# A change to a kernel

A Trainium2 kernel in raw Bass. Each change is traced through the code before it is run; then its result is given, and at the end why.

## The inputs

From the reference program:

~~~python
D_MODEL = 1024
BATCH = 1
SEQ = 1024
DEPTH = 1
MEM_LEN = 256
EPS = 1e-6
SB_HEADS = 16
SB_HEAD_DIM = 64
SB_WIDTH = SB_HEADS * SB_HEAD_DIM
SB_BLOCK = 128
SSD_EXPAND = 2
SSD_INNER = SSD_EXPAND * D_MODEL
SSD_HEAD_DIM = 64
SSD_HEADS = SSD_INNER // SSD_HEAD_DIM
SSD_GROUPS = 4
SSD_HEADS_PER_GROUP = SSD_HEADS // SSD_GROUPS
SSD_STATE = 128
SSD_CONV = 4
SSD_CHUNK = 128
SSD_CONV_DIM = SSD_INNER + 2 * SSD_GROUPS * SSD_STATE
MEM_HEADS = 4
MEM_HEAD_DIM = 256
MEM_WIDTH = MEM_HEADS * MEM_HEAD_DIM
N_BRANCHES = 3
D_FF = 4 * D_MODEL
IN_SIZES = (3 * SB_WIDTH, SSD_INNER, SSD_CONV_DIM, SSD_HEADS, MEM_WIDTH, N_BRANCHES * D_MODEL)
D_IN_PROJ = int(sum(IN_SIZES))
SPLIT_POINTS = tuple(int(v) for v in np.cumsum(IN_SIZES)[:-1])
kernel_name = "hybrid_gated_stickbreak_ssd_memxattn_block"
_drawn_inputs = setup_inputs
def setup_inputs(seed: int = 0) -> dict:
    key = jax.random.key(seed)
    ks = jax.random.split(key, 24)
    nrm = jax.random.normal
    f32 = jnp.float32
    def gain(k, n):
        return 1.0 + 0.05 * nrm(k, (DEPTH, n), f32)
    dt0 = jnp.exp(jax.random.uniform(ks[6], (DEPTH, SSD_HEADS), f32, minval=np.log(1e-3), maxval=np.log(1e-1)))
    dt_bias = dt0 + jnp.log(-jnp.expm1(-dt0))
    return {
        "x": nrm(ks[0], (BATCH, SEQ, D_MODEL), f32),
        "mem": nrm(ks[1], (BATCH, MEM_LEN, D_MODEL), f32),
        "norm_mix_pre": gain(ks[2], D_MODEL),
        "w_in": nrm(ks[3], (DEPTH, D_MODEL, D_IN_PROJ), f32) * D_MODEL ** -0.5,
        "conv_w": nrm(ks[4], (DEPTH, SSD_CONV, SSD_CONV_DIM), f32) * SSD_CONV ** -0.5,
        "conv_b": 0.02 * nrm(ks[5], (DEPTH, SSD_CONV_DIM), f32),
        "dt_bias": dt_bias,
        "a_log": jnp.log(jax.random.uniform(ks[7], (DEPTH, SSD_HEADS), f32, minval=1.0, maxval=16.0)),
        "d_skip": 1.0 + 0.1 * nrm(ks[8], (DEPTH, SSD_HEADS), f32),
        "ssd_norm": gain(ks[9], SSD_INNER),
        "norm_mem": gain(ks[10], D_MODEL),
        "w_mem_kv": nrm(ks[11], (DEPTH, D_MODEL, 2 * MEM_WIDTH), f32) * D_MODEL ** -0.5,
        "w_sb_out": nrm(ks[12], (DEPTH, SB_WIDTH, D_MODEL), f32) * SB_WIDTH ** -0.5,
        "w_ssd_out": nrm(ks[13], (DEPTH, SSD_INNER, D_MODEL), f32) * SSD_INNER ** -0.5,
        "w_mem_out": nrm(ks[14], (DEPTH, MEM_WIDTH, D_MODEL), f32) * MEM_WIDTH ** -0.5,
        "w_o": nrm(ks[15], (DEPTH, D_MODEL, D_MODEL), f32) * D_MODEL ** -0.5,
        "norm_mix_post": gain(ks[16], D_MODEL),
        "norm_mlp_pre": gain(ks[17], D_MODEL),
        "w_up": nrm(ks[18], (DEPTH, D_MODEL, D_FF), f32) * D_MODEL ** -0.5,
        "w_down": nrm(ks[19], (DEPTH, D_FF, D_MODEL), f32) * D_FF ** -0.5,
        "norm_mlp_post": gain(ks[20], D_MODEL),
    }
def setup_inputs(seed=0):
    import zlib
    import numpy as np
    out = dict(_drawn_inputs(seed))
    spreads = {}
    factors = {'conv_b': 16.615, 'norm_mem': 8.0, 'd_skip': 7.632, 'ssd_norm': 8.0}
    for name, (base, spread) in spreads.items():
        noise = np.random.default_rng([zlib.crc32(name.encode()), seed]).standard_normal(out[name].shape)
        drawn = base * np.exp(spread * noise) if base else spread * noise
        out[name] = __import__('jax').numpy.asarray(drawn.astype(out[name].dtype))
    for name, factor in factors.items():
        out[name] = (out[name] * factor).astype(out[name].dtype)
    return out
~~~

## The kernel

This version passes the check below. Parts that the changes do not touch are left out, as marked.

~~~python
from contextlib import ExitStack, contextmanager
from dataclasses import dataclass
from typing import Any
import concourse.bass as bass
from concourse import mybir
F32 = mybir.dt.float32
F32R = mybir.dt.float32r
ALU = mybir.AluOpType
ACT = mybir.ActivationFunctionType
AX_X = mybir.AxisListType.X
P = 128
D = 1024
KB = D // P
S = 1024
TB = S // P
# ... lines 16 to 23 left out
MEM_SCALE = 256.0 ** -0.5
CONV = 4
HIDDEN = -2.0 ** 100
# ... lines 27 to 33 stand in the diff
    with nc.cleanup_on_exit(), ExitStack() as ctx:
        yield ctx
@dataclass
# ... lines 37 to 53 left out
class FrontSignals:
# ... lines 55 to 59 left out
    qk_outs: Any
# ... lines 61 to 66 left out
def split3(hi, lo):
    (ah, bh), (al, bl) = hi, lo
    return ((ah, bh), (ah, bl), (al, bh))
def norm_to_feature_major(nc, name, src, tokens, gain, xh, xl, consts):
    n_pairs = tokens // P // 2
    with stage(nc) as ctx:
        def sb(n, shape, dt=F32):
            return ctx.enter_context(nc.sbuf_tensor(f"{name}_{n}", shape, dt))
        def sem(n):
            return nc.alloc_semaphore(f"{name}_{n}")
# ... lines 77 to 87 left out
        hi_done = [sem(f"hi{s}") for s in range(2)]
# ... lines 89 to 98 left out
        def _(act):
            with act.Fori(0, n_pairs) as i:
                for s in range(2):
# ... lines 102 to 106 left out
                    nc.scalar.activation(root[:, s:s + 1], sums[:, s:s + 1], ACT.Sqrt, scale=1.0 / D,
                                         bias=consts["eps"][:]).then_inc(rooted, 1)
# ... lines 109 to 115 left out
        def _(dve):
            dve.wait_ge(gain_loaded, 16)
            with dve.Fori(0, n_pairs) as i:
                for s in range(2):
# ... lines 120 to 123 left out
                    nc.vector.tensor_scalar(u[:, s], x_tile[:, s], rstd[:, s:s + 1], None,
                                            ALU.mult).then_inc(normed[s], 1)
                for s in range(2):
                    dve.wait_ge(turned_done[s], i + 1)
                    dve.wait_ge(lo_done[s], i)
                    nc.vector.tensor_tensor(
                        scaled[:, s].rearrange("p (k t) -> p k t", k=KB),
                        turned[:, s].rearrange("p (k t) -> p k t", k=KB),
                        gains[:, :, None].broadcast_to([P, KB, P]), ALU.mult).then_inc(gained[s], 1)
                for s in range(2):
                    dve.wait_ge(hi_done[s], i + 1)
                    dve.wait_ge(gained[s], i + 1)
                    hi = xh[:, :, bass.ds(i * 256 + s * P, P)].bitcast(F32)
                    nc.vector.tensor_tensor(xl[:, :, bass.ds(i * 256 + s * P, P)],
                                            scaled[:, s].rearrange("p (k t) -> p k t", k=KB), hi,
# ... lines 139 to 149 left out
class Ring:
    def __init__(self, nc, name, consts, raw, hi, lo):
        self.ones = consts["one"]
        self.raw, self.hi, self.lo = raw, hi, lo
        s = [nc.alloc_semaphore(f"{name}_{n}{i}") for n in ("loaded", "hi", "split", "used")
# ... lines 155 to 159 left out
def round_weights(nc, pool, ring, i, s):
    pool.wait_ge(ring.loaded[s], i * 16 + 16)
    pool.wait_ge(ring.used[s], i)
    nc.gpsimd.tensor_tensor(ring.hi[:, s].rearrange("p k n -> p (k n)"), ring.raw[:, s],
                            ring.ones[:].broadcast_to([P, D]), ALU.mult).then_inc(ring.hi_done[s], 1)
def rest_of_weights(nc, pool, ring, i, s):
    flat = "p k n -> p (k n)"
    pool.wait_ge(ring.hi_done[s], i + 1)
    nc.gpsimd.tensor_tensor(ring.lo[:, s].rearrange(flat), ring.raw[:, s],
                            ring.hi[:, s].rearrange(flat).bitcast(F32), ALU.subtract).then_inc(ring.split[s], 1)
# ... lines 170 to 172 left out
def product(nc, ring, s, xh, xl, out, tokens):
    n = min(tokens, HALF)
    for h in range(tokens // n):
        for k in range(KB):
            for j, (w, x) in enumerate(split3((ring.hi, xh), (ring.lo, xl))):
# ... lines 178 to 180 left out
def front(nc, ctx, a, proj, qk, kv, decay, table, dt_out, kept, xh, xl, consts):
    def sem(n):
        return nc.alloc_semaphore(f"fr_{n}")
    TILES, N_KV, Q = TB + MB, 2 * KB, KB // 2
    RAW, SLOTS, BACK = 4, 2, 5
    S1, S2, S3, A22, S4 = range(BACK)
    FIRST_COLS, LAST_COLS = slice(0, HALF), slice(HALF, S)
    LOWER, UPPER = slice(0, Q), slice(Q, KB)
# ... lines 189 to 194 stand in the diff
    def layout(stack, view, dt):
        def sb(n, shape, dt):
            return stack.enter_context(nc.sbuf_tensor(f"fr_{view}{n}", shape, dt))
        return {"t2": sb("t2", [P, 2, Q, HALF], dt), "t3": sb("t3", [P, 2, Q, HALF], dt), "t4": sb("t4", [P, 2, Q, HALF], dt),
                "w": sb("w", [P, RAW, D], F32), "fh": sb("fh", [P, SLOTS, D], F32R), "fl": sb("fl", [P, SLOTS, D], F32R),
                "back": sb("back", [P, 2 * BACK, HALF], dt), "sums": sb("sums", [P, 2, S], dt),
                "tiles": sb("tiles", [P, 4, S], dt), "hi": sb("hi", [P, 2, S], dt), "p1": sb("p1", [P, 2, HALF], F32)}
    with ExitStack() as plain_view:
        plain = layout(plain_view, "f_", F32)
# ... lines 204 to 206 left out
    raw, fh, fl, hi_tiles = held["w"], held["fh"], held["fl"], held["hi"]
    tiles, tiles_low = plain["tiles"], held["tiles"]
    p1_kept = held["p1"]
    sums = [plain["sums"][:, x // 2, (x % 2) * HALF:(x % 2 + 1) * HALF] for x in range(4)]
    first_low = held["sums"]
    back_hi, back_lo = ([held["back"][:, 2 * x + y] for x in range(BACK)] for y in range(2))
    x_tile = plain["back"][:, 0:8].rearrange("p (s a) n -> p s (a n)", a=2)
    square = plain["back"][:, 8:10].rearrange("p a n -> p (a n)")
    third_hi, third_lo = (held["back"][:, x:x + 2].rearrange("p a n -> p (a n)") for x in (6, 8))
# ... lines 216 to 221 stand in the diff
    B12 = xh[:, LOWER, LAST_COLS], xl[:, LOWER, LAST_COLS]
    T2, T3, T4 = ((held[n][:, 0], held[n][:, 1]) for n in ("t2", "t3", "t4"))
    T1_raw, T2_raw, T3_raw, T4_raw = plain["t2"][:, 0], plain["t2"][:, 1], plain["t3"][:, 1], plain["t4"][:, 1]
    B11_raw, B21_raw = plain["t3"][:, 0], plain["t4"][:, 0]
    stats, gains, warm = small("stats", [P, 3, TILES]), small("gains", [P, 2, KB]), small("warm", [P, 1])
    wd, wdh, wdl = small("wd", [P, KB, 32]), small("wdh", [P, KB, 32], F32R), small("wdl", [P, KB, 32], F32R)
    bias_row, a_row = small("bias", [P, 32]), small("a", [P, 32])
# ... lines 229 to 249 left out
    first_hi, first_lo, first_stored = sem("firsthi"), sem("firstlo"), sem("firstst")
# ... lines 251 to 255 left out
    small_loaded, wd_hi, wd_split, dt_done = sem("small"), sem("wdhi"), sem("wdsplit"), sem("dtdone")
# ... lines 257 to 259 left out
    front_hi, front_split, summed_up = sem("fronthi"), sem("frontsplit"), sem("sums")
    back_done, back_split = [sem(f"backhi{n}") for n in range(BACK)], [sem(f"back{n}") for n in range(BACK)]
# ... lines 262 to 268 stand in the diff
    def by_block(flat):
        return flat.rearrange("p (k t) -> p k t", k=KB)
    def halves_of(i):
        if i < TB:
            return xh[:, :, columns(i)], xl[:, :, columns(i)]
# ... lines 274 to 279 stand in the diff
        return x[:, ::-1] if K0 <= b < Z0 else x
    def quarter_out(c, row, cols):
# ... lines 282 to 285 left out
    def stored_at(b):
        c = (b - 2) // 2
        return out_stored[2 * (c % 2) + b % 2], 16 * (c // 2 + 1)
# ... lines 289 to 296 left out
    def sync(sp, early_loads):
# ... lines 298 to 302 left out
        def load_item(n):
# ... lines 304 to 316 left out
            else:
                src = a["w_in"][BLOCK_PAIRS[(n - FIRST_PAIR_ITEM) // 2][n % 2]]
# ... lines 319 to 322 left out
        def store_first():
            for b in range(2):
                sp.wait_ge(first_hi, b + 1)
                sp.dma_start(qk[0, b], hi_tiles[:, b].bitcast(F32)).then_inc(first_stored, 16)
                sp.wait_ge(first_lo, b + 1)
                sp.dma_start(qk[1, b], first_low[:, b].bitcast(F32)).then_inc(first_stored, 16)
# ... lines 329 to 339 left out
        def store_pair(c):
            for row in range(2):
                b, x = BLOCK_PAIRS[c][row], 2 * (c % 2) + row
                if is_split(c):
                    sp.wait_ge(tile_hi, 2 * c + row + 1)
                    sp.dma_start(qk[0, b], hi_tiles[:, row].bitcast(F32)).then_inc(hi_stored[row], 16)
# ... lines 346 to 351 stand in the diff
        load_tile(0)
        for dst, src in ((gains[:, 0], a["norm_mix_pre"]), (gains[:, 1], a["norm_mem"])):
# ... lines 354 to 361 left out
        for dst, src in ((wd, a["w_dt"]), (bias_row, a["dt_bias"].broadcast_to([P, 32])),
                         (a_row, a["a_log"].broadcast_to([P, 32]))):
            sp.dma_start(dst[:], src).then_inc(small_loaded, 16)
# ... lines 365 to 389 left out
    def gpsimd(pool):
# ... lines 391 to 402 left out
        def weight_sums(c):
# ... lines 404 to 408 left out
            else:
                pool.wait_ge(first_stored, 64)
            nc.gpsimd.tensor_tensor(sums[0], quarter_of(c, 1, 0), quarter_of(c, 1, 1), ALU.add).then_inc(summed_up, 1)
# ... lines 412 to 424 left out
        pool.wait_ge(small_loaded, 48)
# ... lines 426 to 432 left out
        nc.gpsimd.tensor_tensor(T2_raw, T3_raw, B11_raw, ALU.add).then_inc(t_far, 1)
# ... lines 434 to 437 left out
    def tensor(pe):
# ... lines 439 to 476 left out
        def p1(c):
            pe.wait_ge(front_split, c + 1)
            if c >= 2:
                pe.wait_ge(c12_made, c - 1)
# ... lines 481 to 488 left out
        def p2(c):
            if c:
                pe.wait_ge(c22_made, c)
                pe.wait_ge(u4_made, c)
            product(2, c, front_factor(c, 1), B21)
        def p6(c):
            pe.wait_ge(back_split[S2], c + 1)
            if c:
                pe.wait_ge(c11_made, c)
# ... lines 498 to 515 left out
        def p3(c):
            pe.wait_ge(back_split[S4], c + 1)
            if c:
                pe.wait_ge(c21_made, c)
# ... lines 520 to 577 left out
    def scalar(act):
        def root_of(i):
# ... lines 580 to 583 left out
            nc.scalar.activation(stats[:, 1, i:i + 1], stats[:, 0, i:i + 1], ACT.Sqrt, scale=1.0 / D,
                                 bias=consts["eps"][:]).then_inc(rooted, 1)
# ... lines 586 to 648 left out
        def copy_p1(c):
            act.wait_ge(p_done[1], c + 1)
            if c >= 2:
                act.wait_ge(u2_made, c - 1)
                act.wait_ge(c11_made, c - 1)
            nc.scalar.activation(p1_kept[:, c % 2], bank(1, c), ACT.Copy).then_inc(p1_copied, 1)
        def hi_of_tile(c, row):
            if row:
                act.wait_ge(c22_made, c + 1)
                act.wait_ge(c21_made, c + 1)
            else:
                act.wait_ge(c11_made, c + 1)
                act.wait_ge(c12_made, c + 1)
            if c:
                act.wait_ge(hi_stored[row], 16 * c)
                act.wait_ge(tile_lo, 2 * (c - 1) + row + 1)
# ... lines 665 to 670 stand in the diff
                root_of(i)
            if i in (1, 3):
                act.wait_ge(w_loaded[i // 2], 16)
# ... lines 674 to 682 left out
        for m in range(N_KV):
# ... lines 684 to 688 left out
            if m == 6:
# ... lines 690 to 692 left out
                nc.scalar.activation(soft[:], soft[:], ACT.Ln, bias=consts["one"][:]).then_inc(dt_act, 1)
# ... lines 694 to 705 left out
        for which in (A22, S4):
            round_back(which, 0)
        for c in range(PAIRS):
            copy_p1(c)
# ... lines 710 to 715 stand in the diff
                    round_back(which, c + 1)
    def vector(dve):
        def invert(i):
# ... lines 719 to 723 left out
            nc.vector.tensor_scalar(u[:, i % 2], x_tile[:, i % 4], stats[:, 2, i:i + 1], None,
                                    ALU.mult).then_inc(normed, 1)
        def scale_turned(i):
# ... lines 727 to 734 left out
            nc.vector.tensor_tensor(by_block(scaled[:, i % 2]), by_block(turned[i % 2]),
                                    gains[:, which][:, :, None].broadcast_to([P, KB, P]), ALU.mult).then_inc(gained, 1)
        def rest_of_u(i):
            dve.wait_ge(u_hi, i + 1)
            hi, lo = halves_of(i)
            nc.vector.tensor_tensor(lo, by_block(scaled[:, i % 2]), hi.bitcast(F32), ALU.subtract).then_inc(u_split, 1)
# ... lines 741 to 749 left out
        def rest_of_kv(m):
# ... lines 751 to 753 left out
            hi, lo = kv_slot(m)
            nc.vector.tensor_tensor(lo, raw_of(m + 2), hi.bitcast(F32), ALU.subtract).then_inc(kv_split, 1)
# ... lines 756 to 772 left out
        def tile_free(c, row):
            if c >= 2:
                dve.wait_ge(out_stored[2 * (c % 2) + row], 16 * (c // 2))
        def c11(c):
# ... lines 777 to 781 left out
            nc.vector.tensor_tensor(quarter_out(c, 0, FIRST_COLS), bank(2, c), p1_kept[:, c % 2], ALU.add).then_inc(c11_made, 1)
        def make_u2(c):
            dve.wait_ge(p_done[6], c + 1)
            nc.vector.tensor_tensor(quarter_out(c, 0, LAST_COLS), bank(6, c), p1_kept[:, c % 2], ALU.add).then_inc(u2_made, 1)
        def make_u3(c):
# ... lines 787 to 789 left out
            nc.vector.tensor_tensor(quarter_out(c, 1, FIRST_COLS), bank(7, c), quarter_out(c, 0, LAST_COLS),
                                    ALU.add).then_inc(u3_made, 1)
        def make_u4(c):
            dve.wait_ge(u3_made, c + 1)
            x = quarter_out(c, 0, LAST_COLS)
            nc.vector.tensor_tensor(x, bank(5, c), x, ALU.add).then_inc(u4_made, 1)
        def c22(c):
            nc.vector.tensor_tensor(quarter_out(c, 1, LAST_COLS), bank(5, c), quarter_out(c, 1, FIRST_COLS),
                                    ALU.add).then_inc(c22_made, 1)
        def c21(c):
            dve.wait_ge(p_done[4], c + 1)
            dve.wait_ge(c22_made, c + 1)
            x = quarter_out(c, 1, FIRST_COLS)
            nc.vector.tensor_tensor(x, x, bank(4, c), ALU.subtract).then_inc(c21_made, 1)
        def c12(c):
# ... lines 805 to 807 left out
            nc.vector.tensor_tensor(x, bank(3, c), x, ALU.add).then_inc(c12_made, 1)
        def lo_of_tile(c, row):
            dve.wait_ge(tile_hi, 2 * c + row + 1)
# ... lines 811 to 816 stand in the diff
        scale_turned(0)
        for i in range(1, TILES):
# ... lines 819 to 836 left out
        for m in range(N_KV):
# ... lines 838 to 841 left out
            if m == 5:
                dve.wait_ge(small_loaded, 48)
                dve.wait_ge(dt_done, 1)
                nc.vector.tensor_tensor(dt_raw[:], ps_dt, bias_row[:, None, :].broadcast_to([P, TB, 32]),
                                        ALU.add).then_inc(dt_dve, 1)
                dve.wait_ge(dt_dve, 1)
                nc.vector.tensor_scalar(capped[:], dt_raw[:], 40.0, None, ALU.min).then_inc(dt_dve, 1)
            if m == 7:
                dve.wait_ge(dt_act, 3)
                nc.vector.tensor_tensor(dt_out[:], soft[:], dt_raw[:], ALU.max).then_inc(dt_dve, 1)
                nc.vector.tensor_scalar(a_row[:], a_row[:], -1.0, None, ALU.mult).then_inc(dt_dve, 1)
                dve.wait_ge(dt_dve, 4)
                nc.vector.tensor_tensor(da_out[:], dt_out[:], a_row[:, None, :].broadcast_to([P, TB, 32]),
                                        ALU.mult).then_inc(dt_dve, 1)
# ... lines 856 to 864 left out
            if m == 14:
# ... lines 866 to 868 left out
                dve.wait_ge(first_stored, 64)
                nc.vector.tensor_copy(sumsT, ps_csT).then_inc(sumsT_out, 1)
        for which in (A22, S4):
            rest_of_back(which, 0)
        for c in range(PAIRS):
            more = c + 1 < PAIRS
# ... lines 875 to 880 stand in the diff
            c11(c)
            make_u2(c)
# ... lines 883 to 899 left out
    def bank_free(pe, b):
        n = max(x for x in range(len(PRODUCTS) * PAIRS) if x % 8 == b)
        c, p = n // len(PRODUCTS), PRODUCTS[n % len(PRODUCTS)]
        for read in {1: (p1_copied,), 2: (c11_made,), 6: (u2_made,), 7: (u3_made,), 5: (u4_made, c22_made), 4: (c21_made,),
                     3: (c12_made,)}[p]:
            pe.wait_ge(read, c + 1)
# ... lines 906 to 912 stand in the diff
    return (Programs(sync, gpsimd, tensor, scalar, vector),
            FrontSignals(PAIRS, p_done, raw_used, sums_used, bank_free, qk_outs, outs, stored_at, load_kept, b12_back, kv_stored,
                         tables_stored))
def stick_breaking(nc, ctx, before, w_in, conv_w, conv_b, proj, qk, y, uh, ul, consts):
    def sb(n, shape, dt=F32):
        return ctx.enter_context(nc.sbuf_tensor(f"sb_{n}", shape, dt))
    def sem(n):
        return nc.alloc_semaphore(f"sb_{n}")
    KV_BLOCKS = 2 * KB
    w_lo, wtl = sb("wl", [P, 2, KB, P], F32R), sb("wtl", [P, TB, HALF], F32R)
    v_both, out_tile = sb("v", [P, 2, TB, 2, 64], F32R), sb("out", [P, 2, S])
    v_raw, sigm = sb("vraw", [P, S]), sb("sigm", [P, S])
    q_both, k_twice = sb("q", [P, 2, S], F32R), [sb(f"k{a}", [P, 2, S], F32R) for a in range(2)]
    y_tile, beta, _ = sb("y", [P, S]), sb("beta", [P, 3, S]), sb("gap", [P, 3, S])
    w_hi, wth, w_raw = sb("wh", [P, 2, KB, P], F32R), sb("wth", [P, TB, HALF], F32R), sb("w", [P, 2, D])
    ring = Ring(nc, "sb", consts, w_raw, w_hi, w_lo)
    rest, padded = sb("rest", [P, 3, S + 1]), sb("padded", [P, 2, CONV - 1 + S])
    ident_r, hidden_r = sb("identr", [P, P], F32R), sb("hiddenr", [P, P], F32R)
    n_conv = MQ0 - X0
    cw, cb = sb("cw", [P, n_conv, CONV]), sb("cb", [P, n_conv])
    ps_z = ctx.enter_context(nc.psum_tensor("sb_psz", [P, S], F32))
# ... lines 934 to 936 left out
    v_loaded, ones_set, masks_set = sem("vld"), sem("ones"), sem("masks")
    scores, beta_done, keep_done, scanned, weighted = (
# ... lines 939 to 945 stand in the diff
    half_done = sem("halfdone")
# ... lines 947 to 952 stand in the diff
    N = SB_PAIRS * STEPS
    LAG, Y_LAG = 2, 3
    V_AT = 4
# ... lines 956 to 962 stand in the diff
    event_of = [i for i in range(N) for _ in range(AT_STEP[i % TB])]
    units, at_event, upto = [], [], []
# ... lines 965 to 975 left out
    def kind_of(m):
        return kinds[m % PER]
    def begins(m):
        return event_of[m * 2 * PASSES]
    def ends(m, h):
        return event_of[m * 2 * PASSES + h * PASSES + PASSES - 1]
    def gates_before(m):
        return sum(kind_of(x) == "z" for x in range(m))
    def convs_before(m):
        return m - gates_before(m)
    def freed(h, m):
        by_dve = gates_before(m)
        return (drained[h], m - by_dve), (multiplied[h], by_dve)
    def row_of(m):
        return X0 + convs_before(m) if kind_of(m) == "x" else Z0 + Z_EARLY + gates_before(m)
# ... lines 991 to 1010 left out
    def early_loads(sp):
        sp.wait_ge(before.tables_stored, 16 * (1 + 2 * GROUPS))
        for signal, count in [(x, 16 * KV_BLOCKS // 2) for x in before.kv_stored] + before.qk_outs:
            sp.wait_ge(signal, count)
        load(sp, 0)
        for dst, src in ((cw, conv_w), (cb, conv_b)):
            sp.dma_start(dst[:], src).then_inc(small_loaded, 16)
# ... lines 1018 to 1028 left out
    def sync(sp):
        def store(m):
            if kind_of(m) == "x":
                sp.wait_ge(silu_done, convs_before(m) + 1)
# ... lines 1033 to 1035 left out
            sp.dma_start(proj[row_of(m)], out_tile[:, m % 2]).then_inc(g_stored[m % 2], 16)
        for i in range(EVENTS + 4):
            for m in range(2, FILL):
                if i == max(0, begins(m) - 5):
                    load(sp, m)
            for m in range(FILL):
                if i == ends(m, 1) + {"x": 5, "z": 2}[kind_of(m)]:
# ... lines 1043 to 1060 left out
        for s in range(2):
            sp.wait_ge(g_stored[s], 16 * FILL // 2)
# ... lines 1063 to 1065 left out
    def tensor(pe):
# ... lines 1067 to 1083 left out
        def project(first, end):
            for x in range(first, min(end, FILL * 2 * PASSES)):
# ... lines 1086 to 1097 left out
                l, r = split3((ring.hi, uh), (ring.lo, ul))[j]
# ... lines 1099 to 1102 left out
        def score(i):
# ... lines 1104 to 1113 left out
            first = S - cols
# ... lines 1115 to 1163 left out
    def scalar(act):
        def hi(u):
# ... lines 1166 to 1176 left out
        def evacuate(m, h):
            s, cols, kind = m % 2, slice(h * HALF, (h + 1) * HALF), kind_of(m)
            if h:
                act.wait_ge(ring.used[s], m // 2 + 1)
            else:
                act.wait_ge(half_done, m + 1)
# ... lines 1183 to 1197 stand in the diff
        act.wait_ge(zeroed, 1)
        for i in range(EVENTS):
            if i < N:
# ... lines 1201 to 1204 left out
                nc.scalar.activation(rest[:, i % 3, 1:cols + 1], ps_z[:, 0:cols], ACT.Sigmoid,
                                     scale=-0.125).then_inc(keep_done, 1)
                if i >= 3:
                    act.wait_ge(turned, upto[i - 1])
                nc.scalar.activation(beta[:, i % 3, 0:cols], ps_z[:, 0:cols], ACT.Sigmoid,
                                     scale=0.125).then_inc(beta_done, 1)
            for u in at_event[i]:
                hi(u)
            for m in range(FILL):
                if kind_of(m) == "x" and i == ends(m, 1) + 3:
                    sigmoid_of_conv(m)
            for m in range(FILL):
# ... lines 1217 to 1222 stand in the diff
                rows = slice(64 * (g // 2), 64 * (g // 2) + 64)
                act.wait_ge(y_done, G + 1)
                if g == 0 and G:
# ... lines 1226 to 1228 left out
    def gpsimd(pool):
        def round_block(m):
# ... lines 1231 to 1237 left out
            nc.gpsimd.tensor_tensor(ring.hi[:, s].rearrange("p k n -> p (k n)"), ring.raw[:, s],
                                    ring.ones[:].broadcast_to([P, D]), ALU.mult).then_inc(ring.hi_done[s], 1)
        def rest_of_block(m):
            s, flat = m % 2, "p k n -> p (k n)"
            pool.wait_ge(ring.hi_done[s], m // 2 + 1)
            if m < 2:
# ... lines 1244 to 1253 stand in the diff
                if i == max(0, begins(m) - 2) + 1:
                    rest_of_block(m)
            pool.wait_ge(scanned, i + 1)
            pool.wait_ge(beta_done, i + 1)
            nc.gpsimd.tensor_tensor(beta[:, i % 3, 0:cols], beta[:, i % 3, 0:cols], rest[:, i % 3, 0:cols],
                                    ALU.mult).then_inc(weighted, 1)
    def vector(dve):
        def lo(u):
            dve.wait_ge(hi_done, u + 1)
            out, src = moved(u, wtl, 1)
            hi = moved(u, wth, 0)[0].bitcast(F32)
            nc.vector.tensor_tensor(out, src, hi, ALU.subtract).then_inc(lo_done, 1)
# ... lines 1266 to 1286 stand in the diff
            nc.vector.tensor_tensor(out_tile[:, m % 2, cols], ps_g[:, h], out_tile[:, m % 2, cols],
                                    ALU.mult).then_inc(multiplied[h], 1)
        def add_halves(G):
# ... lines 1290 to 1294 left out
            nc.vector.tensor_tensor(half, ps_y[0:64], half, ALU.add).then_inc(y_out, 1)
        dve.wait_ge(before.tables_stored, 16 * (1 + 2 * GROUPS))
        for signal, count in [(x, 16 * KV_BLOCKS // 2) for x in before.kv_stored] + before.qk_outs:
# ... lines 1298 to 1301 left out
        nc.vector.memset(padded[:, :, 0:CONV - 1], 0.0).then_inc(zeroed, 1)
        dve.wait_ge(ones_set, 1)
        dve.wait_ge(small_loaded, 32)
        for i in range(EVENTS):
            if i < N:
# ... lines 1307 to 1309 left out
                nc.vector.tensor_tensor_scan(kept, kept, kept, 1.0, ALU.mult, ALU.bypass).then_inc(scanned, 1)
            for u in at_event[i]:
                lo(u)
# ... lines 1313 to 1323 stand in the diff
            if i >= Y_LAG and (i - Y_LAG) % 4 == 3:
                add_halves((i - Y_LAG) // 4)
    return Programs(sync, gpsimd, tensor, scalar, vector), early_loads
def ssd(nc, w_in, w_out, proj, y, squares, decay, table, dt, d_rows, uh, ul, plain_ul, ps_first, consts):
    with stage(nc) as ctx:
# ... lines 1329 to 1332 left out
        def sem(n):
            return nc.alloc_semaphore(f"ssd_{n}")
        R = HPG
        N = GROUPS * TB
        ring = Ring(nc, "sg", consts, sb("gw", [P, 2, D]), sb("gwh", [P, 2, KB, P], F32R), sb("gwl", [P, 2, KB, P], F32R))
        out_tile = sb("out", [P, 2, S])
# ... lines 1339 to 1350 left out
        part_sq, sum_sq, cb = sb("psq", [P, 2, P]), sb("ssq", [P, 2, P]), sb("cb", [P, P])
# ... lines 1352 to 1356 left out
        small_loaded = sem("small")
# ... lines 1358 to 1361 left out
        shifted, decayed, cb_done = (sem(n) for n in ("shifted", "decayed", "cb"))
# ... lines 1363 to 1371 left out
        g_stored = [sem(f"gstored{s}") for s in range(2)]
# ... lines 1373 to 1379 left out
        def ends(m, h):
            return (m * 2 * PASSES + h * PASSES + PASSES - 1) // SLOT
# ... lines 1382 to 1395 left out
        def _(sp):
# ... lines 1397 to 1400 left out
            def load_x(n):
                g, c = n // TB, n % TB
                src = proj[X0 + g * GB:X0 + (g + 1) * GB].rearrange("k p n -> p k n")[:, :, c * P:(c + 1) * P]
                sp.dma_start(xT[:, n % 2], src).then_inc(x_loaded[n % 2], 16)
            def load_z(n):
                g, c = n // TB, n % TB
                src = proj[Z0 + g * GB:Z0 + (g + 1) * GB].rearrange("k p n -> p k n")[:, :, c * P:(c + 1) * P]
# ... lines 1408 to 1423 left out
            def store_gate(m):
                for h in range(2):
                    sp.wait_ge(half_out[h], m + 1)
                sp.dma_start(proj[G0 + m], out_tile[:, m % 2]).then_inc(g_stored[m % 2], 16)
# ... lines 1428 to 1447 left out
            sp.dma_start(tables[:], table).then_inc(small_loaded, 16)
            sp.dma_start(drow[:], d_rows).then_inc(small_loaded, 16)
# ... lines 1450 to 1495 left out
            for s in range(2):
                sp.wait_ge(stored[s], 16 * N // 2)
                sp.wait_ge(g_stored[s], 16 * GATES // 2)
# ... lines 1499 to 1594 left out
        def _(act):
# ... lines 1596 to 1609 left out
            def evacuate(slot):
                for m in range(GATES + 2):
                    for h in range(2):
                        if m < GATES and ends(m, h) == slot:
                            if h:
                                act.wait_ge(ring.used[m % 2], m // 2 + 1)
                            else:
                                act.wait_ge(half_done, m + 1)
                                if m >= 2:
                                    act.wait_ge(g_stored[m % 2], 16 * (m // 2))
# ... lines 1620 to 1623 left out
            def decay_of(n):
# ... lines 1625 to 1628 left out
                for r in range(R):
                    last = nc.scalar.activation(w[:, b, r], a_row[:, b, r], ACT.Relu, scale=-1.0,
                                                bias=tables[:, 0, c, g * R + r:g * R + r + 1])
                last.then_inc(shifted, 1)
                act.wait_ge(shifted, n + 1)
                nc.scalar.activation(w[:, b], w[:, b], ACT.Exp, scale=-1.0).then_inc(decayed, 1)
# ... lines 1635 to 1645 left out
            act.wait_ge(small_loaded, 32)
# ... lines 1647 to 1690 left out
        def _(pool):
            def rest_of_gate(m):
                s, flat = m % 2, "p k n -> p (k n)"
                pool.wait_ge(ring.hi_done[s], m // 2 + 1)
                nc.gpsimd.tensor_tensor(ring.lo[:, s].rearrange(flat), ring.raw[:, s],
                                        ring.hi[:, s].rearrange(flat).bitcast(F32), ALU.subtract).then_inc(ring.split[s], 1)
# ... lines 1697 to 1700 left out
            def fold_squares(n):
# ... lines 1702 to 1704 left out
                nc.gpsimd.tensor_tensor(part_sq[:], sq[:, 0:2], sq[:, 2:4], ALU.add).then_inc(folded, 1)
# ... lines 1706 to 1708 left out
                nc.gpsimd.tensor_tensor(sum_sq[:, n % 2], part_sq[:, 0], part_sq[:, 1], ALU.add).then_inc(sq_done, 1)
            rest_of_gate(0)
            pool.wait_ge(small_loaded, 32)
            for n in range(N + 1):
                b, g, c = n % 2, n // TB, n % TB
                if n < N:
                    if has_state(n):
# ... lines 1716 to 1718 left out
                        nc.gpsimd.tensor_tensor(
                            xe[:, b], xd[:, b], tables[:, 1, c, g * R:(g + 1) * R][:, :, None].broadcast_to([P, R, 64]),
                            ALU.mult).then_inc(xe_done, 1)
# ... lines 1722 to 1729 left out
                    nc.gpsimd.tensor_tensor(
                        skip[:, b], xT[:, b], drow[:, g * GB:(g + 1) * GB][:, :, None].broadcast_to([P, GB, P]),
                        ALU.mult).then_inc(skip_done, 1)
                    rest_of_gates(2 * n)
                if n and has_state(n - 1) and has_off(n - 1):
                    go, co = (n - 1) // TB, (n - 1) % TB
                    pool.wait_ge(state_done, states(n - 1))
                    nc.gpsimd.tensor_tensor(
                        aged[:], state[:], tables[:, 2, co, go * R:(go + 1) * R][:, :, None].broadcast_to([P, R, 64]),
                        ALU.mult).then_inc(aged_done, 1)
# ... lines 1740 to 1743 left out
                if n:
                    pool.wait_ge(summed, 2 * n)
                    nc.gpsimd.tensor_tensor(yT[:, 1 - b], yT[:, 1 - b], skip[:, 1 - b], ALU.add).then_inc(skipped, 1)
# ... lines 1747 to 1833 left out
def merge_branches(nc, ctx, w_out, proj, kv, y, squares, ssd_gain, merged, yh, yl, plain_yl, ps, first_wh, first_wl, consts):
    gates_of = (0, 1, 1, 2)
    PARTS, PART = 4, 2 * KB
    N, SLOTS = PARTS * KB, PARTS * 2 * KB
    RAW, W_RAW, W_KEPT = 5, 2, 3
# ... lines 1839 to 1843 left out
    def sem(n):
        return nc.alloc_semaphore(f"mg_{n}")
# ... lines 1846 to 1867 left out
    multiplied, summed = sem("mult"), sem("summed")
    gain_loaded, ssq_loaded, g_summed, g_rooted, g_inverted = (
        sem(n) for n in ("gain", "ssqld", "gsum", "groot", "ginv"))
    q_loaded, q_hi, q_split, k_loaded, k_hi, k_split = (
        sem(n) for n in ("qld", "qhi", "qsplit", "kld", "khi", "ksplit"))
    v_loaded, v_turned, v_hi, v_split = (sem(n) for n in ("vld", "vturned", "vhi", "vsplit"))
    scores, topped, lessened, e_done, inverted, prob_done = (
        sem(n) for n in ("scores", "topped", "less", "e", "inverted", "prob"))
# ... lines 1876 to 1976 left out
    def gpsimd(pool):
        flat = "p k n -> p (k n)"
        def split_w(n):
            hi, lo = w_hi[:, n % W_KEPT].rearrange(flat), w_lo[:, n % W_KEPT].rearrange(flat)
# ... lines 1981 to 1987 left out
        def add(n):
# ... lines 1989 to 2097 left out
    def scalar(act, early):
# ... lines 2099 to 2147 left out
        def take_root(g, half):
# ... lines 2149 to 2151 left out
            nc.scalar.activation(rstd[:, g % 2, half * HALF:(half + 1) * HALF], ps_n[:], ACT.Sqrt, scale=1.0 / (GB * P),
                                 bias=consts["eps"][:]).then_inc(g_rooted, 1)
# ... lines 2154 to 2282 left out
def mix_and_mlp(nc, ctx, merge, merged, w_o, x, mix_gain, mlp_gain, w_up, w_down, closing_gain, h, f_kept, dst, consts):
    def sem(n):
        return nc.alloc_semaphore(f"ff_{n}")
# ... lines 2286 to 2306 left out
        sb("end", [P, 32], F32)
# ... lines 2308 to 2310 left out
    with ExitStack() as plain_view:
        plain = layout(plain_view, "f_", F32)
# ... lines 2313 to 2365 left out
        sem(n) for n in ("mixed", "msummed", "mrooted", "minverted", "mscaled", "hadded", "hst"))
# ... lines 2367 to 2370 left out
        sem(n) for n in ("t1made", "t1hi", "t1split", "t2made", "t2hi", "t2split"))
# ... lines 2372 to 2376 left out
    p1_copied, u2_made, u3_made, u4_made, c22_made, c21_made, c12_made = (
        sem(n) for n in ("p1copied", "u2", "u3", "u4", "c22", "c21", "c12"))
    c11_made, c11_out, c22_out, c21_out, c12_out = (sem(n) for n in ("c11", "c11out", "c22out", "c21out", "c12out"))
# ... lines 2380 to 2382 left out
        sem(n) for n in ("dnhi", "dnsplit", "fhi", "fsplit", "blockused", "partdone"))
# ... lines 2384 to 2387 left out
        sem(n) for n in ("summed", "rooted", "inverted", "scaled", "finished", "lastadded", "stored"))
# ... lines 2389 to 2807 left out
    def scalar(act):
        def root_of_mix(t):
# ... lines 2810 to 2813 left out
            nc.scalar.activation(m_stats[:, 1, t:t + 1], m_stats[:, 0, t:t + 1], ACT.Sqrt, scale=1.0 / D,
                                 bias=consts["eps"][:]).then_inc(m_rooted, 1)
        def root_of_h(t):
# ... lines 2817 to 2820 left out
            nc.scalar.activation(m_stats[:, 4, t:t + 1], m_stats[:, 3, t:t + 1], ACT.Sqrt, scale=1.0 / D,
                                 bias=consts["eps"][:]).then_inc(h_rooted, 1)
# ... lines 2823 to 2913 left out
        def root_of_out(t):
# ... lines 2915 to 2925 left out
            nc.scalar.activation(stats[:, 1, t:t + 1], stats[:, 0, t:t + 1], ACT.Sqrt, scale=1.0 / D,
                                 bias=consts["eps"][:] if t < TB // 2 else stats[:, 4, t:t + 1]).then_inc(rooted, 1)
# ... lines 2928 to 3027 left out
    def vector(dve):
# ... lines 3029 to 3064 left out
        def rest_into(pair, plain_sum, j):
            hi, lo = (x[:, :, columns(j)] for x in pair)
# ... lines 3067 to 3127 left out
        def rest_of_front(c):
            dve.wait_ge(front_hi, c + 1)
            hi, lo = (x[:, up_slot(c)].rearrange("p k n -> p (k n)") for x in (mh, ml))
# ... lines 3131 to 3213 left out
        def scale(t):
# ... lines 3215 to 3430 left out
def lay_out(inputs):
# ... lines 3432 to 3435 left out
    def tiles(w):
# ... lines 3437 to 3472 left out
~~~

## The check

Each version is built for the chip and then run in the instruction-level simulator with its race detector on. The run must end, and the outputs must be finite and agree with the reference within bounds. A version can fail by a data race, a semaphore race, a deadlock, NaN or inf, wrong values, a read of memory that it has not written, or a refusal by the build. The simulator fills memory that was never written with NaN and refuses most reads of bytes that still belong to an earlier tile.

## Change 1, to the kernel above

~~~diff
--- before.py
+++ after.py
@@ -27,7 +27,7 @@
 Q0, K0, V0, Z0, X0, B0, C0, MQ0, G0, N_IN = 0, 8, 16, 24, 40, 56, 60, 64, 72, 96
 Y_SB, Y_SSD, Y_MEM, N_Y = 0, 8, 24, 32
 FIRST_PAIRS, FIRST_SPLIT = 2, 6
-Z_EARLY = 0
+Z_EARLY = 8
 FF_CHUNKS = 4
 @contextmanager
 def stage(nc):
@@ -189,6 +189,7 @@
     BLOCK_PAIRS = [(b, b + 1) for b in (*range(2, Z0 + Z_EARLY, 2), *range(MQ0, G0, 2))]
     PAIRS = len(BLOCK_PAIRS)
     N_SPLIT = sum(b < V0 for b, _ in BLOCK_PAIRS)
+    FIRST_GATED, N_GATED = (Z0 - 2) // 2, Z_EARLY // 2
     FIRST_PAIR_ITEM = 2 + N_KV
     PRODUCTS = (1, 5, 2, 6, 7, 4, 3)
     T_ITEMS = (2, 5, 8, 11)
@@ -216,6 +217,7 @@
     u, scaled = plain["sums"], plain["hi"]
     memh, meml = (held["tiles"][:, x:x + 2].rearrange("p a n -> p (a n)").rearrange("p (k m) -> p k m", k=KB) for x in (0, 2))
     dtT = held["p1"][0:32].rearrange("p a n -> p (a n)")
+    sigm = plain["hi"]
     sumsT, grownT = plain["hi"][0:32, 0], plain["hi"][0:32, 1]
     B11, B21, B22 = ((xh[:, ks, cols], xl[:, ks, cols])
                      for ks, cols in ((LOWER, FIRST_COLS), (UPPER, FIRST_COLS), (UPPER, LAST_COLS)))
@@ -262,7 +264,7 @@
     p_done = [None] + [sem(f"p{n}") for n in range(1, 8)]
     p1_copied, c11_made, u2_made, u3_made, u4_made, c22_made, c21_made, c12_made = (
         sem(n) for n in ("p1copied", "c11", "u2", "u3", "u4", "c22", "c21", "c12"))
-    tile_hi, tile_lo = sem("tilehi"), sem("tilelo")
+    tile_hi, tile_lo, tile_sigm, gated = (sem(n) for n in ("tilehi", "tilelo", "tilesigm", "gated"))
     hi_stored, out_stored = [sem(f"hist{x}") for x in range(2)], [sem(f"outst{x}") for x in range(4)]
     def columns(t):
         return slice(t * P, (t + 1) * P)
@@ -274,6 +276,10 @@
         return memh[:, :, columns(i - TB)], meml[:, :, columns(i - TB)]
     def is_split(c):
         return BLOCK_PAIRS[c][0] < V0
+    def is_gate(c):
+        return Z0 <= BLOCK_PAIRS[c][0] < X0
+    def gates_to(c, row):
+        return 2 * (c - FIRST_GATED) + row + 1
     def tile_of(c, row):
         b = BLOCK_PAIRS[c][row]
         x = tiles[:, 2 * (c % 2) + row]
@@ -346,6 +352,8 @@
                     sp.wait_ge(tile_lo, 2 * c + row + 1)
                     sp.dma_start(qk[1, b], tiles_low[:, x].bitcast(F32)).then_inc(out_stored[x], 16)
                 else:
+                    if is_gate(c):
+                        sp.wait_ge(gated, gates_to(c, row))
                     sp.wait_ge(c22_made if row else c11_made, c + 1)
                     sp.wait_ge(c21_made if row else c12_made, c + 1)
                     sp.dma_start(proj[b], tiles[:, x]).then_inc(out_stored[x], 16)
@@ -665,6 +673,13 @@
             else:
                 act.wait_ge(tables_stored, 16 * (1 + 2 * GROUPS))
             nc.scalar.activation(hi_tiles[:, row], tiles[:, 2 * (c % 2) + row], ACT.Copy).then_inc(tile_hi, 1)
+        def sigm_of_tile(c, row):
+            act.wait_ge(c22_made if row else c11_made, c + 1)
+            act.wait_ge(c21_made if row else c12_made, c + 1)
+            act.wait_ge(hi_stored[row], 16 * N_SPLIT)
+            if c > FIRST_GATED:
+                act.wait_ge(gated, gates_to(c - 1, row))
+            nc.scalar.activation(sigm[:, row], tiles[:, 2 * (c % 2) + row], ACT.Sigmoid).then_inc(tile_sigm, 1)
         nc.scalar.activation(warm[:], consts["eps"][:], ACT.Sqrt)
         for i in range(TILES + 2):
             if i < TILES:
@@ -710,6 +725,9 @@
             if c and is_split(c - 1):
                 for row in range(2):
                     hi_of_tile(c - 1, row)
+            if c and is_gate(c - 1):
+                for row in range(2):
+                    sigm_of_tile(c - 1, row)
             if c + 1 < PAIRS:
                 round_front(c + 1)
                 for which in (S1, S2, S3, A22, S4):
@@ -811,6 +829,10 @@
             x = 2 * (c % 2) + row
             nc.vector.tensor_tensor(tiles_low[:, x], tiles[:, x], hi_tiles[:, row].bitcast(F32),
                                     ALU.subtract).then_inc(tile_lo, 1)
+        def gate_of_tile(c, row):
+            dve.wait_ge(tile_sigm, gates_to(c, row))
+            x = tiles[:, 2 * (c % 2) + row]
+            nc.vector.tensor_tensor(x, x, sigm[:, row], ALU.mult).then_inc(gated, 1)
         dve.wait_ge(gains_loaded, 32)
         for i in range(2):
             invert(i)
@@ -875,6 +897,9 @@
             if c and is_split(c - 1):
                 for row in range(2):
                     lo_of_tile(c - 1, row)
+            if c and is_gate(c - 1):
+                for row in range(2):
+                    gate_of_tile(c - 1, row)
             if more:
                 rest_of_front(c + 1)
                 rest_of_back(S1, c + 1)
@@ -906,7 +931,7 @@
     def uses(x, pairs):
         return 16 * len(range(x // 2, pairs, 2))
     hi_outs = [(hi_stored[x], 16 * N_SPLIT) for x in range(2)]
-    qk_outs = [(first_stored, 64)] + hi_outs + [(out_stored[x], uses(x, N_SPLIT)) for x in range(4)]
+    qk_outs = [(first_stored, 64), (gated, 2 * N_GATED)] + hi_outs + [(out_stored[x], uses(x, N_SPLIT)) for x in range(4)]
     outs = hi_outs + [(out_stored[x], uses(x, PAIRS)) for x in range(4)]
     raw_used = ((summed_up, 4 * PAIRS), (front_split, PAIRS), (back_split[A22], PAIRS))
     sums_used = tuple((back_split[x], PAIRS) for x in (S1, S2, S3, S4))
@@ -939,7 +964,7 @@
         sem(n) for n in ("scores", "beta", "keep", "scanned", "weighted"))
     turned, hi_done, lo_done = sem("turned"), sem("hi"), sem("lo")
     y_done, y_upper, y_out, stored = sem("ydone"), sem("yupper"), sem("yout"), sem("stored")
-    kinds = "xzxxz"
+    kinds = "xxxz"
     PER = len(kinds)
     ps_g = ctx.enter_context(nc.psum_tensor("sb_psg", [P, 2, HALF], F32))
     small_loaded, zeroed = sem("small"), sem("zeroed")
@@ -947,6 +972,7 @@
     drained = [sem(f"drained{h}") for h in range(2)]
     z_sigm = [sem(f"zsigm{h}") for h in range(2)]
     multiplied = [sem(f"multiplied{h}") for h in range(2)]
+    TAPS, tapped = CONV - 1, sem("tapped")
     conv_step, sigm_done, silu_done = sem("convstep"), sem("sigm"), sem("silu")
     g_stored = [sem(f"gstored{s}") for s in range(2)]
     STEPS = 2 * TB
@@ -956,7 +982,7 @@
     EVENTS = N + Y_LAG
     FILL = SB_PAIRS * PER
     PASSES = KB * 3
-    AT_STEP = (8, 10, 12, 14, 16, 18, 20, 22)
+    AT_STEP = (5, 7, 9, 11, 13, 15, 17, 19)
     fill_from = [0]
     for i in range(N):
         fill_from.append(fill_from[-1] + AT_STEP[i % TB])
@@ -1183,15 +1209,25 @@
                 if kind == "z" and m >= 2:
                     act.wait_ge(g_stored[s], (m // 2) * 16)
                 if kind == "x" and convs_before(m) >= 2:
-                    act.wait_ge(conv_step, (convs_before(m) - 1) * CONV)
+                    act.wait_ge(conv_step, (convs_before(m) - 1) * TAPS)
             if kind == "x":
                 nc.scalar.activation(padded[:, convs_before(m) % 2, CONV - 1 + h * HALF:CONV - 1 + (h + 1) * HALF],
                                      ps_g[:, h], ACT.Copy).then_inc(drained[h], 1)
             else:
                 nc.scalar.activation(out_tile[:, s, cols], ps_g[:, h], ACT.Sigmoid).then_inc(z_sigm[h], 1)
+        def first_tap(m):
+            n, s = convs_before(m), m % 2
+            act.wait_ge(drained[0], n + 1)
+            act.wait_ge(drained[1], n + 1)
+            if n == 0:
+                act.wait_ge(small_loaded, 32)
+            if m >= 2:
+                act.wait_ge(g_stored[s], (m // 2) * 16)
+            nc.scalar.activation(out_tile[:, s], padded[:, n % 2, 0:S], ACT.Identity, scale=cw[:, n, 0:1],
+                                 bias=cb[:, n:n + 1]).then_inc(tapped, 1)
         def sigmoid_of_conv(m):
             n = convs_before(m)
-            act.wait_ge(conv_step, (n + 1) * CONV)
+            act.wait_ge(conv_step, (n + 1) * TAPS)
             if n:
                 act.wait_ge(silu_done, n)
             nc.scalar.activation(sigm[:], out_tile[:, m % 2], ACT.Sigmoid).then_inc(sigm_done, 1)
@@ -1217,6 +1253,8 @@
                 for h in range(2):
                     if ends(m, h) == i:
                         evacuate(m, h)
+                if kind_of(m) == "x" and ends(m, 1) == i:
+                    first_tap(m)
             if i >= Y_LAG and (i - Y_LAG) % 4 == 3:
                 G = (i - Y_LAG) // 4
                 g = G % 4
@@ -1244,10 +1282,16 @@
                 pool.wait_ge(before.p_done[6], before.pairs)
             nc.gpsimd.tensor_tensor(ring.lo[:, s].rearrange(flat), ring.raw[:, s],
                                     ring.hi[:, s].rearrange(flat).bitcast(F32), ALU.subtract).then_inc(ring.split[s], 1)
+        def silu(m):
+            pool.wait_ge(sigm_done, convs_before(m) + 1)
+            nc.gpsimd.tensor_tensor(out_tile[:, m % 2], out_tile[:, m % 2], sigm[:], ALU.mult).then_inc(silu_done, 1)
         round_block(0)
         rest_of_block(0)
         for i in range(N):
             cols = (i % TB + 1) * P
+            for m in range(FILL):
+                if kind_of(m) == "x" and i == min(ends(m, 1) + 4, N - 1):
+                    silu(m)
             for m in range(1, FILL):
                 if i == max(0, begins(m) - 2):
                     round_block(m)
@@ -1266,21 +1310,13 @@
         def convolve(m, taps):
             n, s = convs_before(m), m % 2
             for tap in taps:
-                if tap == 0:
-                    for h in range(2):
-                        dve.wait_ge(drained[h], n + 1)
-                    if m >= 2:
-                        dve.wait_ge(g_stored[s], (m // 2) * 16)
-                    nc.vector.tensor_scalar(out_tile[:, s], padded[:, n % 2, 0:S], cw[:, n, 0:1], cb[:, n:n + 1],
-                                            ALU.mult, ALU.add).then_inc(conv_step, 1)
+                if tap == 1:
+                    dve.wait_ge(tapped, n + 1)
                 else:
-                    dve.wait_ge(conv_step, n * CONV + tap)
-                    nc.vector.scalar_tensor_tensor(
-                        out_tile[:, s], padded[:, n % 2, tap:tap + S], cw[:, n, tap:tap + 1],
-                        out_tile[:, s], ALU.mult, ALU.add).then_inc(conv_step, 1)
-        def silu(m):
-            dve.wait_ge(sigm_done, convs_before(m) + 1)
-            nc.vector.tensor_tensor(out_tile[:, m % 2], out_tile[:, m % 2], sigm[:], ALU.mult).then_inc(silu_done, 1)
+                    dve.wait_ge(conv_step, n * TAPS + tap - 1)
+                nc.vector.scalar_tensor_tensor(
+                    out_tile[:, s], padded[:, n % 2, tap:tap + S], cw[:, n, tap:tap + 1],
+                    out_tile[:, s], ALU.mult, ALU.add).then_inc(conv_step, 1)
         def silu_of_gate(m, h):
             cols = slice(h * HALF, (h + 1) * HALF)
             dve.wait_ge(z_sigm[h], gates_before(m) + 1)
@@ -1313,11 +1349,9 @@
             for m in range(FILL):
                 end = ends(m, 1)
                 if kind_of(m) == "x" and i == end + 1:
-                    convolve(m, range(2))
+                    convolve(m, range(1, 2))
                 if kind_of(m) == "x" and i == end + 2:
                     convolve(m, range(2, CONV))
-                if kind_of(m) == "x" and i == end + 4:
-                    silu(m)
                 for h in range(2):
                     if kind_of(m) == "z" and i == ends(m, h):
                         silu_of_gate(m, h)
~~~

### Trace

1. The hunks in order.
 - `Z_EARLY` goes 0 to 8.
 - `front` gets `FIRST_GATED, N_GATED`, the view `sigm = plain["hi"]`, semaphores `tile_sigm` and `gated`, and helpers `is_gate` and `gates_to`.
 - `store_pair` waits on `gated`. ACT gets `sigm_of_tile` and DVE gets `gate_of_tile`.
 - `qk_outs` gets `(gated, 2 * N_GATED)`.
 - In `stick_breaking`, `kinds` becomes "xxxz" and `AT_STEP` shrinks.
 - `TAPS, tapped` are new. Tap 0 moves to ACT as `first_tap`, and `silu` moves from DVE to Pool with `min(ends(m, 1) + 4, N - 1)`. DVE keeps taps 1 to 3.

2. Counts. `BLOCK_PAIRS` now has range(2, 32, 2), 15 pairs, plus 4 for 64..71, so `PAIRS` = 19. `FIRST_GATED` = 11 and blocks 24..31 are pairs 11..14. `N_SPLIT` is 7 (b = 2..14). `outs` takes 10 stores for slots 0 and 1 and 9 for slots 2 and 3, derived from `PAIRS`. `FILL` = 8·4 = 32: 24 x blocks (rows 40..63, equal to `n_conv`) and 8 z blocks (rows 32..39). Rows 24..31 come from the front, so all of Z is covered once. Passes: 32·48 = 1536; sum(5..19) = 96, times 16 groups of 8 = 1536. The counts agree.

3. Does `sigm` overwrite live bytes of `hi_tiles`? It waits `act.wait_ge(hi_stored[row], 16 * N_SPLIT)` = 112, all 7 stores of that row. That does not cover the DVE read in `lo_of_tile(6)`. However, `tile_free(8)` waits `out_stored` ≥ 64 on slots 0 and 1, whose fourth store is pair 6, issued by SP after `tile_lo`. `c11_made` ≥ 12 on ACT follows that on DVE. The read is ordered through real semaphores.

4. Gate counters. Pair 11: `tile_sigm` waits are 1 and 2, and `gated` reaches 2. Pair 12 row 0: ACT waits `gated` ≥ 1, so the product that read `sigm[:, 0]` is over; DVE then waits `tile_sigm` ≥ 3. Pair 14 row 1: `gated` reaches 8 = 2·4. Pair 14 is handled in iteration 15, which exists because 15 < 19, so no gate pair is dropped at the loop end.

5. Is the tile final when sigmoid reads it? Row 0 is `c11` and `c12`, row 1 `c22` and `c21`; both are waited on ACT. `make_u3` and `make_u4` read row 0 before `c12`. The in-place DVE product is ordered after them through `tile_sigm`, not mere issue order. Z blocks are outside `K0 <= b < Z0`, so no reversal. The store waits `gated`, and slot reuse waits `out_stored`. The stored value x·sigmoid(x) is what `silu_of_gate` stores for late z rows.

6. Can the front deadlock? `sigm_of_tile(c)` sits exactly where `hi_of_tile(c)` does, after `copy_p1(c + 1)`, and DVE has `gate_of_tile` before `rest_of_front(c + 1)`. ACT issues `round_front(c + 1)` after it. Sigmoid needs products of pair c only, which need neither of those. The SP loop that places `store_pair`, `load_item` and `early_loads` is left out; the new `gated` ≥ 8 wait in `early_loads` would need the loads of pair 15 issued earlier. No printed line shows otherwise.

7. The overlap behind the `qk_outs` entry: `front`'s `hi` lies at 124..132 KiB of its layout, and summing the `sb` tensors puts ring `w` at the same offset if the bases agree. `load(sp, 0)` follows the `gated` wait, so that overlap closes.

8. Event table. Cumulative passes per 8 events: 5, 12, 21, 32, 45, 60, 77, 96. Even m begins at 8k and ends halves at 8k+3 and 8k+5; odd m begins at 8k+5, ends at 8k+6 and 8k+7. For m = 0: tap 0 at ACT 5, DVE 6 and 7, sigmoid 8, Pool 9, store 10. For m = 1: 7, 8 and 9, 10, 11, 12. m = 2 first taps at 13, waiting `g_stored[0]` ≥ 16 (store at 10). z block m = 3 evacuates at 14, after the store of m = 1 at 12; its own store is 17, and m = 5 taps at 23.

9. `first_tap` operands. `padded` is written by ACT itself, and both `drained` waits cover that read-after-write. Columns 0..2 come from the DVE memset, covered by `act.wait_ge(zeroed, 1)`. `cw` and `cb` are covered by `small_loaded` ≥ 32. Scale and bias are [P,1] operands, which the Trainium skill allows for ACTIVATE. The value is cw·x + cb, as before.

10. Do the removed DVE waits lose an order? `drained` and `g_stored` moved to ACT ahead of `tapped`, which tap 1 waits at n + 1. Tap 2 waits `conv_step` ≥ 3n + 1 and tap 3 waits 3n + 2. Reuse of `padded`: for n = 2 the evacuation waits (2 − 1)·3 = 3, all of conv 0, and conv 0's ACT read precedes its `conv_step` through `tapped`.

11. Pool `silu`: it waits `sigm_done` n + 1, which follows the three DVE taps through `conv_step`. `sigm` is reused only after `silu_done` ≥ n, SP stores after `silu_done`, and the next tap 0 waits on that store. Both operands are SBUF, legal for Pool. Each core reads its own partitions, so the core-to-core warning does not bite.

12. The last trip: m = 30, n = 23, ends at 125, DVE at 126 and 127, sigmoid at ACT event 128, but Pool's `silu` is clamped to event 127, ahead of the `weighted` product of step 127. Does ACT event 128 need that product? It first runs `hi(u)` for its units; `LAG` is 2, and `act.wait_ge(turned, upto[i - 1])` guarding beta of step i − 3 agrees, so event 128 treats step 126, made at Pool event 126. DVE's scan of 127 needs only `keep_done`. At ACT event 127, (127 − 3) % 4 = 0, so no y wait. The sigmoid fires, Pool goes on, and step 127 is turned at event 129.

13. Ends: SP runs to event 134; stores are m = 31 at 129 and m = 30 at 130, and each `g_stored` reaches 256 = 16·32/2. Ring timing: `round_block(2)` at Pool 6 needs block 0, done at PE event 5; `rest_of_block(31)` is at 124, before block 31 begins at 125. PSUM halves stay guarded by `freed`.

14. Weighing: no printed line leaves an access unordered or a count short. The riskiest new access is Pool's clamped `silu(30)`, a possible cycle, closed by the two-event lag that makes event 128 need only step 126. The second is `sigm` over `hi_tiles`, closed by `hi_stored` with `tile_free`. The remaining doubt is the hidden SP loop in `front`. The forecast is that the version passes.

Verdict before the run: it passes the check (chance of passing: 85 in 100).

### Result

The version passed the check. It also gave the right result on a Trainium2 chip.

## Why change 1 passed

A near version failed with a semaphore race:

~~~text
SemaphoreRace: Activation (I-8805) increments semaphore 224:sb_convstep from 3 to 4 and is not ordered after DVE (I-11115)'s wait for it >= 2, which can be met by DVE (I-11104) (incremented it to 2) and also by this update: on hardware the wait may pass after either.
~~~

From that version to this one (the hunks that bear on the fault; 2 others are left out):

~~~diff
--- before.py
+++ after.py
@@ -973,4 +973,5 @@
     z_sigm = [sem(f"zsigm{h}") for h in range(2)]
     multiplied = [sem(f"multiplied{h}") for h in range(2)]
+    TAPS, tapped = CONV - 1, sem("tapped")
     conv_step, sigm_done, silu_done = sem("convstep"), sem("sigm"), sem("silu")
     g_stored = [sem(f"gstored{s}") for s in range(2)]
@@ -1209,5 +1210,5 @@
                     act.wait_ge(g_stored[s], (m // 2) * 16)
                 if kind == "x" and convs_before(m) >= 2:
-                    act.wait_ge(conv_step, (convs_before(m) - 1) * CONV)
+                    act.wait_ge(conv_step, (convs_before(m) - 1) * TAPS)
             if kind == "x":
                 nc.scalar.activation(padded[:, convs_before(m) % 2, CONV - 1 + h * HALF:CONV - 1 + (h + 1) * HALF],
@@ -1224,8 +1225,8 @@
                 act.wait_ge(g_stored[s], (m // 2) * 16)
             nc.scalar.activation(out_tile[:, s], padded[:, n % 2, 0:S], ACT.Identity, scale=cw[:, n, 0:1],
-                                 bias=cb[:, n:n + 1]).then_inc(conv_step, 1)
+                                 bias=cb[:, n:n + 1]).then_inc(tapped, 1)
         def sigmoid_of_conv(m):
             n = convs_before(m)
-            act.wait_ge(conv_step, (n + 1) * CONV)
+            act.wait_ge(conv_step, (n + 1) * TAPS)
             if n:
                 act.wait_ge(silu_done, n)
@@ -1304,11 +1311,11 @@
             n, s = convs_before(m), m % 2
             for tap in taps:
-                dve.wait_ge(conv_step, n * CONV + tap)
+                if tap == 1:
+                    dve.wait_ge(tapped, n + 1)
+                else:
+                    dve.wait_ge(conv_step, n * TAPS + tap - 1)
                 nc.vector.scalar_tensor_tensor(
                     out_tile[:, s], padded[:, n % 2, tap:tap + S], cw[:, n, tap:tap + 1],
                     out_tile[:, s], ALU.mult, ALU.add).then_inc(conv_step, 1)
-        def silu(m):
-            dve.wait_ge(sigm_done, convs_before(m) + 1)
-            nc.vector.tensor_tensor(out_tile[:, m % 2], out_tile[:, m % 2], sigm[:], ALU.mult).then_inc(silu_done, 1)
         def silu_of_gate(m, h):
             cols = slice(h * HALF, (h + 1) * HALF)
~~~

The riskiest place is the convolution chain, now split over two engines. `first_tap` on ACT increments only `tapped`; DVE's taps 1 to 3 alone increment `conv_step`. So `dve.wait_ge(conv_step, n * TAPS + tap - 1)` can be met only by the preceding DVE taps, and `dve.wait_ge(tapped, n + 1)` counts only ACT's own taps.

In the near version `first_tap` ended in `.then_inc(conv_step, 1)`, with four increments per convolution. The wait for `>= 2` is conv 0's tap 2 (`n * CONV + tap`). I-11104, which brought the value to 2, is likely tap 1, and I-8805 likely conv 1's first tap: m = 1 ends at event 7, the event in which DVE issues taps 2 and 3 of m = 0. For m = 1 neither the `drained` waits nor the skipped `g_stored` wait holds that ACT instruction behind conv 0. Its increment could therefore stand in for tap 1's, letting tap 2 read `out_tile` too early.

The message points to the rule: a wait must not be satisfiable by a different increment that is ordered after neither the wait nor the increments that the wait counted. ACT may still run ahead here, but only `tapped` moves. The thresholds in `evacuate` and `sigmoid_of_conv` became multiples of `TAPS` = 3 to match. In the starting kernel DVE made all four increments.

The trace in hindsight. The forecast was right. A statement is off, without changing a conclusion: step 6 slips an index, since `sigm_of_tile(c)` and `gate_of_tile(c)` run in iteration c + 1, so the `round_front` and `rest_of_front` that follow them are those of pair c + 2. Step 10 decided the matter: tap 1 on `tapped` at n + 1, tap 2 at 3n + 1, tap 3 at 3n + 2, and buffer reuse at 3 for n = 2, all of which recount. It did not ask which engines increment `conv_step`, nor say that ACT's tap for m = 1 can run ahead of conv 0's DVE taps, the risk the near run exposed. Step 12 inferred the lag from `LAG` and one wait while the unit table is left out; step 6 rested on the left-out SP loop, and step 13's ring reuse on left-out Pool waits. The pass shows that none of these places deadlocks in the simulator, and the chip run also ended with right results.

To carry over. When one step of a counted chain moves to another engine that can run ahead to the next round, check that no wait on the shared count can be met by the moved step's later increment; here a separate semaphore for that engine, with every threshold rescaled, kept the chain ordered.
